# A change to a kernel

A Trainium2 kernel in raw Bass. Each change is traced through the code before it is run; then its result is given, and at the end why.

## The inputs

From the reference program:

~~~python
D_MODEL = 1024
BATCH = 1
SEQ = 256
DEPTH = 2
GRID_W = 64
CTX_LEN = 256
N_MIXERS = 2
N_HEADS = 16
HEAD_DIM = D_MODEL // N_HEADS
NA_KH = 8
NA_KW = 16
NA_QCB = NA_KW
NA_KCB = 2 * NA_KW
WA_KV_HEADS = 4
WA_GROUPS = N_HEADS // WA_KV_HEADS
WA_WINDOW = 128
WA_BLOCK = 128
D_FF = 2816
FFN_RES = 0.5
ROPE_BASE = 10000.0
N_MOD = 9
ALPHA = (2 * DEPTH) ** 0.25
BETA = (8 * DEPTH) ** -0.25
LN_EPS = 1e-5
NEG_INF = -1e30
N_NA_LAYERS = (DEPTH + 1) // 2
N_WA_LAYERS = DEPTH // 2
EPS = 1e-6
FFN_DIM = 1408
Q_BLOCK = 128
SB_HEADS = 4
SB_HEAD_DIM = 64
SB_WIDTH = SB_HEADS * SB_HEAD_DIM
ML_HEADS = 4
ML_HEAD_DIM = 128
ML_WIDTH = ML_HEADS * ML_HEAD_DIM
ML_CHUNK = 128
ML_CONV = 4
ML_FORGET_BIAS_LO = 3.0
ML_FORGET_BIAS_HI = 6.0
MLA_HEADS = 4
MLA_NOPE = 64
MLA_ROPE = 32
MLA_QK = MLA_NOPE + MLA_ROPE
MLA_V = 64
MLA_WIDTH = MLA_HEADS * MLA_V
MLA_Q_RANK = 256
MLA_KV_RANK = 128
ROPE_THETA = 10000.0
N_BRANCH = 3
N_IN = sum(w for _, w in SEGMENTS)
_drawn_inputs = setup_inputs
def setup_inputs(seed=0):
    out = dict(first_inputs(seed))
    for name, value in second_inputs(seed + 1).items():
        if name != "x":
            out[name + "_2"] = value
    return out
def setup_inputs(seed=0):
    import zlib
    import numpy as np
    out = dict(_drawn_inputs(seed))
    spreads = {}
    factors = {'b_mod': 4.81,
     'na_rpb': 8.0,
     'wa_sinks': 8.0,
     'ffn1_norm_2': 4.368,
     'mix_norm_2': 3.165,
     'ml_conv_b_2': 50.69,
     'ml_out_norm_2': 7.252,
     'mla_q_norm_2': 8.0,
     'mla_kv_norm_2': 8.0,
     'mla_q_gain_2': 8.0,
     'mla_k_gain_2': 8.0,
     'ffn2_norm_2': 5.486}
    for name, (base, spread) in spreads.items():
        noise = np.random.default_rng([zlib.crc32(name.encode()), seed]).standard_normal(out[name].shape)
        drawn = base * np.exp(spread * noise) if base else spread * noise
        out[name] = __import__('jax').numpy.asarray(drawn.astype(out[name].dtype))
    for name, factor in factors.items():
        out[name] = (out[name] * factor).astype(out[name].dtype)
    return out
~~~

## The kernel

This version passes the check below. Parts that the changes do not touch are left out, as marked.

~~~python
from contextlib import ExitStack
import numpy as np
import concourse.bass as bass
from concourse import mybir
P = 128
D = 1024
KC = D // P
S = 256
T2 = 2 * S
FF = 2816
HALF = FF // 2
FC = HALF // P
# ... lines 13 to 22 left out
START_CHUNKS = 2 * KC
# ... lines 24 to 35 left out
class Tally:
    def __init__(self, sem, name, book):
        self.sem, self.name, self.book, self.n = sem, name, book, 0
    def up(self, label=None):
        self.n += 1
        if label is not None:
            self.book[(self.name, label)] = self.n
        return self.sem, 1
    def here(self):
        return self.sem, self.n
    def at(self, *label):
        label = label[0] if len(label) == 1 else label
        if (self.name, label) not in self.book:
            self.book.setdefault("missing", set()).add((self.name, label))
        return self.sem, self.book.get((self.name, label), 1)
def columns(*widths):
    at, out = 0, {}
# ... lines 53 to 56 left out
CONST1, N_CONST1 = columns(("ident", P), ("mean1024", P), ("na_mask", GRID_W), ("rope_perm", P),
# ... lines 58 to 68 left out
def const_arrays():
# ... lines 70 to 73 left out
        at, n = cols[name]
# ... lines 75 to 78 left out
    put(c1, CONST1, "mean1024", np.full((P, P), 1 / 1024))
# ... lines 80 to 125 left out
def plan():
# ... lines 127 to 133 left out
    for j, what in enumerate("qkv"):
# ... lines 135 to 150 left out
    for ph in phases.values():
        ph.u0 = u
        u += ph.n
    return phases
def build(nc, A, book):
# ... lines 156 to 165 left out
    banks = ctx.enter_context(nc.psum_tensor("banks", [P, 8, 512], F32))
# ... lines 167 to 170 left out
    squares = sb("squares", [P, 2, T2])
    sums = sb("sums", [P, 2, T2])
# ... lines 173 to 175 left out
    var = sums[:, 0]
# ... lines 177 to 242 left out
    def probs(n, side):
        return (scaled, sums)[n % 2][:, side]
# ... lines 245 to 249 left out
    na_bias = (squares, mod_slot[:, 0].rearrange("p (a b) -> p a b", a=2))
    window_tables = mod_slot[:, 0]
    assert N_CONSTW == D
    def c(name):
        table, cols = next((t, n) for t, n in ((k1, CONST1), (window_tables, CONSTW), (k2, CONST2)) if name in n)
        at, n = cols[name]
        return table[:, at:at + n]
    def vec2(l, name, k=0, n=1):
        at = VEC2[name][0] + k
# ... lines 259 to 279 left out
    PE_, ACT_, DVE_, POOL_ = tally("pe_step"), tally("act_step"), tally("dve_step"), tally("pool_step")
# ... lines 281 to 283 left out
    def plus(x, k, it):
        return x if it is None else x + k * it
# ... lines 286 to 293 left out
    def split_hi(act, u, it=None, early=False):
        if u >= n_units or (it is None and u in split_early and not early):
            return
        act.wait_ge(landed[u % 2], plus(16 * (u // 2 + 1), 16, it))
        if u >= 2:
            act.wait_ge(product, plus(2 * (u - 1), 4, it))
        act.copy(whi[u % 2][:, 0:unit_size[u]], raw[u % 2][:, 0:unit_size[u]]).then_inc(hi_done, 1)
    def split_lo(dve, u, it=None, early=False):
        if u >= n_units or (it is None and u in split_early and not early):
            return
        n = unit_size[u]
        dve.wait_ge(hi_done, plus(u + 1, 2, it))
        dve.tensor_tensor(wlo[u % 2][:, 0:n], raw[u % 2][:, 0:n], whi[u % 2][:, 0:n].bitcast(F32),
                          ALU.subtract).then_inc(lo_done, 1)
    def sweep(e, ph, one, tail=0):
# ... lines 309 to 326 left out
    def feature_major(pe, u, half, chunks, x_hi, x_lo, T, out=None, arrived=None):
        out = banks[:, bank(u, half), 0:T] if out is None else out
        for n, k in enumerate(chunks):
            if arrived is not None:
# ... lines 331 to 373 left out
    def mod_products(dve, n, it=None, source=None, ready=None):
        source_of_start = source is not None
        source = mod_slot[:, n % 2] if source is None else source
        ready = (mod_landed[n % 2], plus(16 * ((n - START_CHUNKS) // 2 + 1), 32, it)) if ready is None else ready
        dve.wait_ge(*ready)
        flat_mods = mods[:].rearrange("p l m v -> p (l m v)")
        junk = squares[:].rearrange("p a b -> p (a b)")
        for v in range(2):
# ... lines 382 to 384 left out
            dve.scalar_tensor_tensor(junk, source, 1.0, crow[:, v], ALU.mult, ALU.mult,
                                     accum_out=flat_mods[:, bass.ds(2 * n + v + 8 * it, 1)] if it is not None
# ... lines 387 to 415 left out
    def mod_start_dve(dve):
        dve.wait_ge(*ACT_.at("c silu"))
        for n in range(KC):
            mod_products(dve, n, None, shift_start[:, n % START_SLOTS],
                         (shift_landed[n % START_SLOTS], 16 * (n // START_SLOTS + 1)))
            if n == KC - 2:
                split_lo(dve, 0)
        dve.wait_ge(inputs_loaded, 16 * N_INPUTS)
        ag, ab = VEC1["ln_g"][0], VEC1["ln_b"][0]
        dve.tensor_scalar(gA[:].rearrange("p s k -> p (s k)"), v1[:, ag:ag + 6 * KC], ALPHA, None, ALU.mult)\
            .then_inc(*DVE_.up())
        dve.tensor_scalar(bA[:].rearrange("p s k -> p (s k)"), v1[:, ab:ab + 6 * KC], ALPHA, None, ALU.mult)\
            .then_inc(*DVE_.up())
        vectors_dve(dve, (0, 1), "in", 0)
    def vectors_dve(dve, chunks, *parts):
        ag, ab = VEC1["ln_g"][0], VEC1["ln_b"][0]
        first, last = chunks[0] * KC, (chunks[-1] + 1) * KC
        mv = mods[:].rearrange("p l m v -> p (l m) v")[:, first:last]
        at = VEC1["b_mod"][0]
        bias = v1[:, at + first:at + last].rearrange("p (m o) -> p m o", o=1)
        dve.wait_ge(mod_done, 2 * (last - KC))
        if first == 0:
            dve.wait_ge(*PE_.at("scale columns"))
            scales = banks[:, 6, 0:2 * KC].rearrange("p (m v) -> p m v", v=2)
        for v in range(2):
            if first == 0:
                for a, sums_ in ((0, mv[:, 0:KC, v:v + 1]), (KC, scales[:, :, v:v + 1])):
                    dve.tensor_tensor(mv[:, a:a + KC, v:v + 1], sums_, bias[:, a:a + KC], ALU.add)\
                        .then_inc(*DVE_.up())
                continue
            dve.tensor_tensor(mv[:, :, v:v + 1], mv[:, :, v:v + 1], bias, ALU.add).then_inc(*DVE_.up())
        dve.wait_ge(*DVE_.here())
        for what, s in zip(parts[0::2], parts[1::2]):
            l, j = s // 3, s % 3
            for v in range(2):
                s1, s0 = vS1[:, s, :, v], vS0[:, s, :, v]
                g, b = (v1[:, a + KC * (s - 1):a + KC * s] for a in (ag, ab)) if s else (None, None)
                if s == 6:
                    dve.tensor_copy(s1, g).then_inc(*DVE_.up())
                    dve.tensor_copy(s0, b).then_inc(*DVE_.up())
                    continue
                shift, scale, gated_by = (mods[:, l, (3 * j + m) * KC:(3 * j + m + 1) * KC, v] for m in range(3))
                if what == "gate":
                    dve.tensor_scalar(vG[:, s, :, v], gated_by, 1.0 if j == 1 else 0.5, None, ALU.mult)\
                        .then_inc(*DVE_.up())
                    continue
                dve.tensor_scalar(s1, scale, 1.0, None, ALU.add).then_inc(*DVE_.up())
                dve.wait_ge(*DVE_.here())
                if s == 0:
                    dve.tensor_copy(s0, shift).then_inc(*DVE_.up(("shift", v)))
                    continue
                dve.tensor_tensor(s0, b, s1, ALU.mult).then_inc(*DVE_.up())
                dve.wait_ge(*DVE_.here())
                dve.tensor_tensor(s0, s0, shift, ALU.add).then_inc(*DVE_.up())
                dve.tensor_tensor(s1, s1, g, ALU.mult).then_inc(*DVE_.up())
        dve.wait_ge(*DVE_.here())
    VECTORS_AFTER = {
        "L0.ffn0.in0": ((2, 3), ("gate", 0)), "L0.ffn0.in1": ((4, 5), ("in", 1, "gate", 1)),
        "L0.v": ((6, 7, 8), ("in", 2, "gate", 2)), "L0.ffn1.in0": ((9, 10), ("in", 3)),
        "L0.ffn1.in1": ((11, 12), ("gate", 3)), "L1.ffn0.in0": ((13, 14), ("in", 4, "gate", 4)),
        "L1.ffn0.in1": ((15, 16, 17), ("in", 5, "gate", 5, "in", 6))}
    def vectors_after(dve, name):
        if name in VECTORS_AFTER:
            chunks, parts = VECTORS_AFTER[name]
            vectors_dve(dve, chunks, *parts)
    def start_act(act):
        act.dma_start(c_cols[:], A["c_cols"]).then_inc(c_cols_loaded, 16)
        for k in range(START_SLOTS):
            scale_load(act, k)
        act.wait_ge(c_cols_loaded, 16)
        act.activation(c_cols[:], c_cols[:], ACT.Silu).then_inc(*ACT_.up("c columns"))
        act.wait_ge(crow_loaded, 16)
        act.activation(crow[:], crow[:], ACT.Silu).then_inc(*ACT_.up("c silu"))
        for k in range(START_SLOTS, KC):
            scale_load(act, k)
        split_hi(act, 0)
        act.wait_ge(*PE_.at("scale rows"))
        for half in range(2):
            act.copy(scale_rows()[:, half * T2:(half + 1) * T2], banks[0:2, 4 + half, :])\
                .then_inc(*ACT_.up("scale rows"))
        split_hi(act, 1, early=True)
    def kinds(T):
        return ((0, 0, S), (1, S, T2)) if T == T2 else ((0, 0, S),)
    def squares_act(act, s, T, source, ccs):
        for cc in ccs:
            act.wait_ge(*source(cc))
            if cc >= 2:
# ... lines 503 to 509 stand in the diff
                    pool.tensor_copy(sums[:, 0, 0:T], h[:, 0, 0:T]).then_inc(*POOL_.up(("sum", s, cc)))
                else:
                    pool.wait_ge(*POOL_.at("sum", s, cc - 1))
                    pool.tensor_tensor(sums[:, 0, 0:T], sums[:, 0, 0:T], h[:, cc, 0:T], ALU.add)\
                        .then_inc(*POOL_.up(("sum", s, cc)))
            pool.wait_ge(*ACT_.at("sq", s, cc))
            if cc == 0:
                pool.tensor_copy(sums[:, 1, 0:T], squares[:, 0, 0:T]).then_inc(*POOL_.up(("sq sum", s, cc)))
            else:
                pool.wait_ge(*POOL_.at("sq sum", s, cc - 1))
# ... lines 520 to 555 stand in the diff
            .then_inc(*DVE_.up(("centred", s, cc)))
    def layer_input_act(act, s, T, ready, scale, shift, x_hi, src=None):
        for cc in range(KC):
            if ready is not None:
                act.wait_ge(*ready(cc))
            x = h[:, cc] if src is None else src(cc)
            for kind, a, b in kinds(T):
                args = dict(scale=scale(cc, kind)) | ({} if shift is None else dict(bias=shift(cc, kind)))
                act.activation(x_hi[:, cc, a:b], x[:, a:b], ACT.Identity, **args)\
                    .then_inc(*ACT_.up(("u hi", s, cc)))
            if shift is None:
                continue
            if cc >= 2:
                act.wait_ge(*DVE_.at("u", s, cc - 2))
            act.activation(full_u[:, cc % 2, 0:S], x[:, 0:S], ACT.Identity, scale=scale(cc, 0),
                           bias=shift(cc, 0)).then_inc(*ACT_.up(("full", s, cc)))
    def full_ctx_pool(pool, s):
        for cc in range(KC):
            pool.wait_ge(*(DVE_.at("n", s, cc) if s else DVE_.at("shift", 1)))
            if cc >= 2:
                pool.wait_ge(*DVE_.at("u", s, cc - 2))
            pool.tensor_scalar(full_u[:, cc % 2, S:T2], h[:, cc, S:T2], vS1[:, s, cc, 1:2], vS0[:, s, cc, 1:2],
                               ALU.mult, ALU.add).then_inc(*POOL_.up(("full", s, cc)))
    def low_dve(dve, s, T, cc, x_hi, x_lo):
        dve.wait_ge(*ACT_.at("full", s, cc))
        if T == T2:
            dve.wait_ge(*POOL_.at("full", s, cc))
        dve.tensor_tensor(x_lo[:, cc, 0:T], full_u[:, cc % 2, 0:T], x_hi[:, cc, 0:T].bitcast(F32),
                          ALU.subtract).then_inc(*DVE_.up(("u", s, cc)))
    def normed(cc):
        return (scaled, full_u)[cc // 2 % 2][:, cc % 2]
    def low2_dve(dve, s, l, name, cc, x_hi, x_lo):
        dve.wait_ge(*ACT_.at("u hi", s, cc))
        dve.scalar_tensor_tensor(x_lo[:, cc, 0:S], normed(cc)[:, 0:S], vec2(l, name, cc),
                                 x_hi[:, cc, 0:S].bitcast(F32), ALU.mult, ALU.subtract)\
            .then_inc(*DVE_.up(("u", s, cc)))
    def residual_pool(pool, s, T):
        if s < 5:
            full_ctx_pool(pool, s)
            pool.wait_ge(*POOL_.at("full", s, KC - 1))
        for cc in range(KC):
            pool.wait_ge(*ACT_.at("full", s, cc))
            if s == 0:
                pool.tensor_scalar(h[:, cc, 0:T], h[:, cc, 0:T], ALPHA, None, ALU.mult)\
                    .then_inc(*POOL_.up(("h", s, cc)))
            else:
                pool.tensor_scalar(h[:, cc, 0:T], h[:, cc, 0:T], gA[:, s - 1, cc:cc + 1],
                                   bA[:, s - 1, cc:cc + 1], ALU.mult, ALU.add).then_inc(*POOL_.up(("h", s, cc)))
    def last_evicted(ph):
        return lambda cc: (evicted, ph.u0 + cc // 2 + 1)
    def scale1(s):
        return lambda cc, kind: vS1[:, s, cc, kind:kind + 1]
# ... lines 608 to 615 stand in the diff
            if cc < KC:
# ... lines 617 to 626 stand in the diff
            layer_input_act(act, s, T, lambda cc: DVE_.at("n", s, cc), scale1(s), shift1(s), uhi)
            return
        for cc in range(KC):
            act.wait_ge(*DVE_.at("n", s, cc))
            act.activation(h[:, cc, 0:T], h[:, cc, 0:T], ACT.Identity, scale=vS1[:, s, cc, 0:1],
                           bias=vS0[:, s, cc, 0:1]).then_inc(*ACT_.up(("h", s, cc)))
    FOLDED = {7: (0, "ffn1_norm"), 9: (0, "ffn2_norm"), 10: (1, "ffn1_norm"), 12: (1, "ffn2_norm")}
    def folded_hi_act(act, s, cc):
        l, name = FOLDED[s]
        act.activation(u2hi[:, cc, 0:S], h[:, cc, 0:S], ACT.Identity, scale=vec2(l, name, cc))\
            .then_inc(*ACT_.up(("u hi", s, cc)))
    def folded_lo_dve(dve, s, cc):
        l, name = FOLDED[s]
        dve.wait_ge(*ACT_.at("u hi", s, cc))
        dve.scalar_tensor_tensor(u2lo[:, cc, 0:S], h[:, cc, 0:S], vec2(l, name, cc),
                                 u2hi[:, cc, 0:S].bitcast(F32), ALU.mult, ALU.subtract)\
            .then_inc(*DVE_.up(("u", s, cc)))
# ... lines 644 to 650 stand in the diff
        dve.tensor_tensor(vX0[:], vS0[:, s, :, 0], gain, ALU.mult).then_inc(*DVE_.up(("vX", s)))
        centre_dve(dve, s, S)
        dve.wait_ge(*ACT_.at("rstd", s))
        for cc in range(KC + 1):
            if cc < KC:
# ... lines 656 to 663 stand in the diff
                dve.tensor_scalar(h[:, k, 0:S], h[:, k, 0:S], vS1[:, s, k, 0:1], vS0[:, s, k, 0:1],
# ... lines 665 to 672 stand in the diff
            act.wait_ge(*DVE_.at("n", s, cc))
# ... lines 674 to 680 stand in the diff
                if cc >= 4:
                    dve.wait_ge(*DVE_.at("u", s, cc - 4))
                dve.tensor_tensor(normed(cc)[:, 0:S], h[:, cc, 0:S], rstd[:, 0:S], ALU.mult)\
# ... lines 684 to 689 stand in the diff
                        x_hi, src=normed)
    seen, at = {}, 0
    for name, ph in phases.items():
        if ".in" in name:
            seen[name] = at
            at += ph.n
    WIDE = dict(hi=fhi, lo=flo, a=silu_a, full=hidden)
    NARROW = dict(hi=f2hi, lo=f2lo, a=silu_a2, full=hidden2)
    folded_seen, at = {}, 0
    for name in ("M0.ffn0.in0", "M0.ffn1.in0", "M1.ffn0.in0", "M1.ffn1.in0"):
        folded_seen[name] = at
        at += phases[name].n
    def folded_in_act(act, name, buf):
        ph = phases[name]
        def one(u, i, it):
            f, g = seen[name] + u - ph.u0, folded_seen[name] + u - ph.u0
            if u == ph.u0:
                split_hi(act, u + 1)
            act.wait_ge(f_scaled, plus(g + 1, 2, it))
            act.activation(buf["a"][:, u % 2, 0:S], buf["a"][:, u % 2, 0:S], ACT.Silu).then_inc(f_silu, 1)
            if it is not None or u + 1 < ph.u0 + ph.n:
                split_hi(act, u + 2, it)
            act.wait_ge(f_full, plus(g + 1, 2, it))
            act.copy(buf["hi"][:, i, 0:S], buf["full"][:, u % 2, 0:S]).then_inc(f_hi, 1)
        sweep(act, ph, one, 2)
    def folded_in_dve(dve, name, s, buf):
        ph = phases[name]
        def one(u, i, it):
            f, g = seen[name] + u - ph.u0, folded_seen[name] + u - ph.u0
            if u == ph.u0:
                split_lo(dve, u + 1)
                dve.wait_ge(*ACT_.at("rstd", s))
            dve.wait_ge(product, plus(2 * u + 1, 4, it))
            if f >= 2:
                dve.wait_ge(f_split, plus(f - 1, 2, it))
            dve.tensor_tensor(buf["a"][:, u % 2, 0:S], banks[:, bank(u, 0), 0:S], rstd[:, 0:S], ALU.mult)                .then_inc(f_scaled, 1)
            dve.wait_ge(product, plus(2 * u + 2, 4, it))
            dve.tensor_tensor(buf["full"][:, u % 2, 0:S], banks[:, bank(u, 1), 0:S], rstd[:, 0:S], ALU.mult)                .then_inc(evicted, 1)
            dve.wait_ge(evicted, plus(u + 1, 2, it))
            dve.wait_ge(f_silu, plus(f + 1, 2, it))
            dve.tensor_tensor(buf["full"][:, u % 2, 0:S], buf["a"][:, u % 2, 0:S], buf["full"][:, u % 2, 0:S],
                              ALU.mult).then_inc(f_full, 1)
            if it is not None or u + 1 < ph.u0 + ph.n:
                split_lo(dve, u + 2, it)
            dve.wait_ge(f_hi, plus(f + 1, 2, it))
            dve.tensor_tensor(buf["lo"][:, i, 0:S], buf["full"][:, u % 2, 0:S],
                              buf["hi"][:, i, 0:S].bitcast(F32), ALU.subtract).then_inc(f_split, 1)
        sweep(dve, ph, one, 2)
    def ffn_in_pe(pe, name, s, T, x_hi, x_lo):
        ph = phases[name]
        def one(u, i, it):
            if ph in after_norm and u == ph.u0:
                first_unit(pe, ph, s, x_hi, x_lo, T)
                if s in FOLDED:
                    means_pe(pe, s, S, None)
                return
            start_unit(pe, u, it)
            for half in range(2):
                feature_major(pe, u, half, range(KC), x_hi, x_lo, T).then_inc(product, 1)
        sweep(pe, ph, one)
    def ffn_in_act(act, name, T, buf):
        ph = phases[name]
        def one(u, i, it):
            f = seen[name] + u - ph.u0
            split_hi(act, u + 1, it)
            act.wait_ge(product, plus(2 * u + 1, 4, it))
            if u >= 2:
                act.wait_ge(evicted, plus(u - 1, 2, it))
            act.activation(buf["a"][:, u % 2, 0:T], banks[:, bank(u, 0), 0:T], ACT.Silu).then_inc(f_silu, 1)
            act.wait_ge(evicted, plus(u + 1, 2, it))
            act.copy(buf["hi"][:, i, 0:T], buf["full"][:, u % 2, 0:T]).then_inc(f_hi, 1)
        sweep(act, ph, one)
    def ffn_in_dve(dve, name, T, buf):
        ph = phases[name]
        def one(u, i, it):
            f = seen[name] + u - ph.u0
            split_lo(dve, u + 1, it)
            dve.wait_ge(product, plus(2 * u + 2, 4, it))
            dve.wait_ge(f_silu, plus(f + 1, 2, it))
            if f >= 2:
                dve.wait_ge(f_split, plus(f - 1, 2, it))
            dve.tensor_tensor(buf["full"][:, u % 2, 0:T], buf["a"][:, u % 2, 0:T], banks[:, bank(u, 1), 0:T],
                              ALU.mult).then_inc(evicted, 1)
            dve.wait_ge(f_hi, plus(f + 1, 2, it))
            dve.tensor_tensor(buf["lo"][:, i, 0:T], buf["full"][:, u % 2, 0:T],
                              buf["hi"][:, i, 0:T].bitcast(F32), ALU.subtract).then_inc(f_split, 1)
            if it is not None and name in MOD_FIRST:
                for n in range(2):
                    mod_products(dve, MOD_FIRST[name] + 2 * ((u - ph.u0) % 2) + n, it)
        sweep(dve, ph, one)
        vectors_after(dve, name)
    def ffn_out_pe(pe, name, T, buf):
        ph, before = phases[name], seen[name.replace("out", "in")]
        for i in range(ph.n):
            start_unit(pe, ph.u0 + i)
            for half in range(2):
                feature_major(pe, ph.u0 + i, half, range(FC), buf["hi"], buf["lo"], T,
                              arrived=(lambda k: (f_split, before + k + 1)) if i + half == 0 else None)\
                    .then_inc(product, 1)
    def out_pe(pe, name, T, x_hi, x_lo, arrived):
        ph = phases[name]
        for i in range(ph.n):
            start_unit(pe, ph.u0 + i)
            for half in range(2):
                feature_major(pe, ph.u0 + i, half, range(KC), x_hi, x_lo, T,
                              arrived=arrived if i + half == 0 else None).then_inc(product, 1)
    def out_act(act, name, s=None, T=None):
        ph = phases[name]
        for i in range(ph.n):
            split_hi(act, ph.u0 + i + 1)
            if s in FOLDED:
# ... lines 801 to 808 stand in the diff
            u = ph.u0 + i
            split_lo(dve, u + 1)
            if s in FOLDED and i:
                for cc in (2 * i - 2, 2 * i - 1):
                    folded_lo_dve(dve, s, cc)
            for half in range(2):
                cc = 2 * i + half
                dve.wait_ge(product, 2 * u + half + 1)
                if ready is not None:
                    dve.wait_ge(*ready(cc))
                for kind, a, b in kinds(T):
                    ins = dve.scalar_tensor_tensor(h[:, cc, a:b], banks[:, bank(u, half), a:b], gated_by(cc, kind),
                                                   h[:, cc, a:b], ALU.mult, ALU.add)
            ins.then_inc(evicted, 1)
            if name in MOD_FIRST:
                for n in range(2):
                    mod_products(dve, MOD_FIRST[name] + 2 * i + n)
        if s in FOLDED:
            for cc in (KC - 2, KC - 1):
                folded_lo_dve(dve, s, cc)
            split_lo(dve, TAKES[s].u0 + 1, early=True)
    def gate1(s):
        return lambda cc, kind: vG[:, s, cc, kind:kind + 1]
    def block1_ffn(engine, e, tag, s, T):
        after = dict(s=s + 1, T=T)
        if engine == "pe":
            for half in range(2):
                ffn_in_pe(e, f"{tag}.in{half}", s, T, uhi, ulo)
                ffn_out_pe(e, f"{tag}.out{half}", T, WIDE)
            means_pe(e, s + 1, T, last_evicted(phases[f"{tag}.out1"]))
        if engine == "act":
            for half in range(2):
                ffn_in_act(e, f"{tag}.in{half}", T, WIDE)
                out_act(e, f"{tag}.out{half}", **(after if half else {}))
        if engine == "dve":
            for half in range(2):
                ffn_in_dve(e, f"{tag}.in{half}", T, WIDE)
                out_dve(e, f"{tag}.out{half}", T, gate1(s),
                        last_evicted(phases[f"{tag}.out0"]) if half else lambda cc: POOL_.at("h", s, cc))
        if engine == "pool":
            for part in ("in0", "out0", "in1"):
                if f"{tag}.{part}" in MOD_FIRST:
                    mod_loads(e, f"{tag}.{part}")
            sums_pool(e, s + 1, T, last_evicted(phases[f"{tag}.out1"]), True)
    def score_bank(n, side):
        return 4 * (n % 2) + side
    def attention_pe(pe, tag, steps):
        def scores(n):
            if n >= 2:
                pe.wait_ge(*ACT_.at(tag, "exp", n - 2))
            for side, t in enumerate(steps[n]["tiles"]):
                pe.matmul(banks[:, score_bank(n, side), 0:steps[n]["n"]], t["q"], t["k"], start=True, stop=True)\
                    .then_inc(*PE_.up((tag, "scores", n)))
        def transposes(n):
            w = steps[n]["n"]
            if n >= 1:
                pe.wait_ge(*ACT_.at(tag, "probs_t", n - 1))
            for side in range(2):
                pe.wait_ge(*DVE_.at(tag, "probs", n, side))
                for j in range(w // P):
                    mm = pe.transpose(banks[:, 2 + side, j * P:(j + 1) * P], probs(n, side)[:, j * P:(j + 1) * P],
                                      ident)
                mm.then_inc(*PE_.up((tag, "transposed", n, side)))
        def values(n):
            t = steps[n]
            pe.wait_ge(*ACT_.at(tag, "probs_t", n))
            if t["first"] and t["group"] >= 2:
                pe.wait_ge(*DVE_.at(tag, "out", t["group"] - 2))
            last = t["n"] // P - 1
            for j in range(last + 1):
                for side, tile in enumerate(t["tiles"]):
                    p0, a = tile["at"]
                    mm = pe.matmul(banks[p0:p0 + HD, 6 + t["group"] % 2, a:a + P], tile["v"][j],
                                   probs_t(n, side, t["most"])[:, j * P:(j + 1) * P],
                                   start=(j == 0), stop=(j == last))
            mm.then_inc(*PE_.up((tag, "values", n)))
        N = len(steps)
        scores(0)
        scores(1)
        for n in range(N + 1):
# ... lines 889 to 894 left out
    def attention_act(act, tag, steps, y_hi):
        N = len(steps)
        for n in range(N + 2):
            if n < N:
                w = steps[n]["n"]
                for side, t in enumerate(steps[n]["tiles"]):
# ... lines 901 to 907 left out
                    if t["sink"] is not None:
# ... lines 909 to 919 left out
            if n >= 2 and steps[n - 2]["last"]:
# ... lines 921 to 925 left out
    def attention_max_dve(dve, tag, n, side, t):
# ... lines 927 to 930 left out
        if t["added"] is None:
            dve.tensor_reduce(nmax, sc, AX.X, ALU.max, negate=True).then_inc(*DVE_.up((tag, "max", n, side)))
            return
        if t["added ready"] is not None:
            dve.wait_ge(*t["added ready"])
        w = t["added"].shape[-1]
        part = sc[:, 0:w]
        floor = NEG if t["sink"] is None else t["sink"]
# ... lines 939 to 951 left out
    def attention_dve(dve, tag, steps, y_hi, y_lo):
        N = len(steps)
        for n in range(N + 3):
            if n < N:
                dve.wait_ge(*PE_.at(tag, "scores", n))
                for side, t in enumerate(steps[n]["tiles"]):
                    attention_max_dve(dve, tag, n, side, t)
            if 1 <= n <= N:
                m = n - 1
                for side, t in enumerate(steps[m]["tiles"]):
# ... lines 962 to 964 left out
                    if t["sink"] is not None:
# ... lines 966 to 972 left out
            if n >= 3 and steps[n - 3]["last"]:
# ... lines 974 to 982 left out
    def na_steps():
        steps = []
        for ck in range(KC):
            for t in range(4):
                k0 = 0 if t < 2 else S
                tiles = []
                for side in range(2):
# ... lines 990 to 994 left out
                    tiles[-1]["added ready"] = POOL_.at("bias", hd) if t == 0 else None
                steps.append(step(tiles, group=ck, chunk=ck, first=(t == 0), last=(t == 3), width=T2, most=T2))
        return steps
    def wa_steps():
        steps = []
        for ck in range(KC):
            for t in range(2):
                tiles = []
                for side in range(2):
# ... lines 1004 to 1009 left out
                    tiles[-1]["added ready"] = None
                steps.append(step(tiles, group=ck, chunk=ck, first=(t == 0), last=(t == 1), width=S, most=T2))
        return steps
    def qkv_pe(pe, tag, s, Tq):
        for what, T in (("q", Tq), ("k", T2)):
# ... lines 1015 to 1023 left out
        ph = phases[f"{tag}.v"]
# ... lines 1025 to 1032 left out
    def qkv_act(act, tag, Tq):
        for what, T, dst, scale in (("q", Tq, qT, HD ** -0.5), ("k", T2, kT, 1.0)):
            ph = phases[f"{tag}.{what}"]
            for i in range(ph.n):
                u = ph.u0 + i
                split_hi(act, u + 1)
# ... lines 1039 to 1042 left out
        ph = phases[f"{tag}.v"]
        for i in range(ph.n):
            u = ph.u0 + i
            split_hi(act, u + 1)
# ... lines 1047 to 1051 left out
    def qkv_dve(dve, tag):
        for what in "qkv":
            name = f"{tag}.{what}"
            ph = phases[name]
            for i in range(ph.n):
                split_lo(dve, ph.u0 + i + 1)
# ... lines 1058 to 1062 left out
        ph = phases[f"{tag}.v"]
# ... lines 1064 to 1072 left out
    def wa_rope_dve(dve):
        qkv_done(dve, "L1")
        dve.wait_ge(window_loaded, 16)
        for j in range(10):
            x = qT[:, j, 0:S] if j < KC else kT[:, j - KC, 0:S]
            t = squares[:, j % 2, 0:S]
# ... lines 1079 to 1083 left out
    def bias_pool(pool):
# ... lines 1085 to 1092 left out
        for ck in range(KC):
            for side in range(2):
                pool.wait_ge(bias_loaded[ck % 2][side], 16 * (ck // 2 + 1))
                bias = na_bias[ck % 2][:, side, :].rearrange("p (r c) -> p r c", c=GRID_W)
                pool.tensor_tensor(bias, bias, mask, ALU.add).then_inc(*POOL_.up(("bias", 2 * ck + side)))
# ... lines 1098 to 1103 left out
    def early(l, k):
# ... lines 1105 to 1113 left out
    sT, w_buf, n_buf = squares, scaled, sums
# ... lines 1115 to 1127 left out
    def sb_bufs(r):
        def pair(ap):
            return ap.rearrange("p (a b) -> p a b", a=2)
        buffers = ((squares[:, :, 0:384], sums[:, :, 0:384], scaled[:, :, 0:384]),
# ... lines 1132 to 1228 left out
    def ml_k_tokens_pe(pe, l):
        z_evicted(pe, l, 11)
        for hd in range(4):
            mm = pe.transpose(banks[:, early(l, 0), hd * P:(hd + 1) * P], mlqk[:, 4 + hd, 0:P], ident)
        mm.then_inc(*PE_.up(("ml k tokens", l)))
    def ml_state_pe(pe, l):
        pe.wait_ge(*ACT_.at("ml k end", l))
        pe.wait_ge(*ACT_.at("mla q scale", l))
        for hd in range(4):
            kd = full_u[:, 0, hd * P:(hd + 1) * P]
            pe.matmul(banks[:, early(l, 0), hd:hd + 1], kd, c("ones")[:, 0:1], start=True, stop=True)
            mm = pe.matmul(banks[:, early(l, 1), hd * P:(hd + 1) * P], kd, mlv[:, 0, hd * P:(hd + 1) * P], start=True, stop=True)
# ... lines 1241 to 1249 left out
    def ml_inter_pe(pe, l):
        q = mlqk[:, 0:4]
        pe.wait_ge(*ACT_.at("ml state", l))
        for hd in range(4):
            mm = pe.matmul(banks[:, early(l, 0), hd * P:(hd + 1) * P], q[:, hd, P:S], full_u[:, 1, hd * P:(hd + 1) * P],
                           start=True, stop=True)
        mm.then_inc(*PE_.up(("ml inter", l)))
        for hd in range(4):
            pe.matmul(banks[:, early(l, 1), 8 + hd:9 + hd], q[:, hd, P:S], slot(ABS)[:, hd:hd + 1], start=True, stop=True)
        for j in range(8):
            mm = pe.matmul(banks[:, early(l, 1), j:j + 1], flat(sT)[:, j * P:(j + 1) * P], c("ones")[:, 0:1],
# ... lines 1261 to 1292 left out
    def ml_k_end_act(act, l):
        act.wait_ge(*ACT_.at("ml exps", l))
        act.wait_ge(*PE_.at("ml k tokens", l))
        for hd in range(4):
            act.activation(full_u[:, 0, hd * P:(hd + 1) * P], banks[:, early(l, 0), hd * P:(hd + 1) * P], ACT.Copy,
                           scale=slot(EXPS)[:, hd:hd + 1]).then_inc(*ACT_.up(("ml k end", l)))
    def ml_state_act(act, l):
        act.wait_ge(*PE_.at("ml state", l))
        act.copy(full_u[:, 1, :], banks[:, early(l, 1), :]).then_inc(*ACT_.up())
        act.copy(slot(ABS)[:, 0:4], banks[:, early(l, 0), 0:4]).then_inc(*ACT_.up(("ml state", l)))
    def ml_inter_act(act, l):
        act.wait_ge(*PE_.at("ml inter", l))
        for hd in range(4):
            act.activation(flat(n_buf)[:, (4 + hd) * P:(5 + hd) * P], banks[:, early(l, 0), hd * P:(hd + 1) * P], ACT.Copy,
                           scale=slot(EXPS)[:, 4 + hd:5 + hd]).then_inc(*ACT_.up(("ml inter", l)))
    def ml_squares_act(act, l):
        act.wait_ge(*DVE_.at("ml sum", l))
# ... lines 1310 to 1322 left out
    def conv_dve(dve, l, j):
        for tap in range(4):
            for cc in (2 * j, 2 * j + 1):
                x, w = conv_in[:, cc, tap:tap + S], vec2(l, "conv_w", 8 * tap + cc)
                if tap == 0:
                    dve.wait_ge(*POOL_.at("conv pad", l))
# ... lines 1329 to 1346 left out
        tt, up = dve.tensor_tensor, DVE_.up
# ... lines 1348 to 1379 left out
    def ml_sum_dve(dve, l):
# ... lines 1381 to 1383 left out
        dve.tensor_tensor(nb, banks[:, 7, :], nb, ALU.add).then_inc(*DVE_.up(("ml sum", l)))
    def ml_den_dve(dve, l):
        tt, up = dve.tensor_tensor, DVE_.up
# ... lines 1387 to 1389 left out
        dve.tensor_copy(den, banks[:, early(l, 1), 0:12]).then_inc(*up())
# ... lines 1391 to 1432 left out
    def mla_ms_pe(pe, l):
        pe.wait_ge(*ACT_.at("mla latent squares", l))
# ... lines 1435 to 1456 left out
    def mla_q_scale_pe(pe, l):
        z_evicted(pe, l, 11)
        for t in range(2):
            out = banks[:, early(l, 1), 4 * t:4 * t + 4]
# ... lines 1461 to 1467 left out
    def mla_q_rope_pe(pe, l):
        pe.wait_ge(*ACT_.at("mla q squares", l))
# ... lines 1470 to 1479 left out
    def mla_k_ms_pe(pe, l):
        z_evicted(pe, l, 12)
        pe.wait_ge(*ACT_.at("mla k squares", l))
# ... lines 1483 to 1486 left out
    def mla_latent_squares_act(act, l):
        z_evicted(act, l, Z_KV)
        act.activation(flat(mix_a)[:, 0:S], ckv, ACT.Square).then_inc(*ACT_.up(("mla latent squares", l)))
# ... lines 1490 to 1509 left out
    def mla_q_act(act, l):
# ... lines 1511 to 1513 left out
        act.activation(q_squares[0:QK], q, ACT.Square).then_inc(*ACT_.up(("mla q squares", l)))
    def mla_q_scale_act(act, l):
        act.wait_ge(*PE_.at("mla q scale", l))
        act.activation(slot(QSCALE), banks[:, early(l, 1), 0:8], ACT.Ln, scale=float(QK), bias=c("mla_eps")).then_inc(*ACT_.up())
        act.wait_ge(*ACT_.here())
        act.activation(slot(QSCALE), slot(QSCALE), ACT.Exp, scale=-0.5).then_inc(*ACT_.up(("mla q scale", l)))
    def mla_k_squares_act(act, l):
        act.wait_ge(*PE_.at("mla k", l))
        act.activation(k_squares[0:HD], heads(bank_row[0:HD, 4 * 512:6 * 512]), ACT.Square)\
            .then_inc(*ACT_.up(("mla k squares", l)))
# ... lines 1524 to 1541 left out
    def mla_q_rope_dve(dve, l):
        turned = heads(flat(squares))[0:QK]
# ... lines 1544 to 1559 left out
    def mla_out(l, pair):
        return early(l, 0) if pair else 5
# ... lines 1562 to 1639 left out
    def mix_pe(pe, l, s):
        ph = phases[f"M{l}.z"]
        for i in range(ph.n):
            u = ph.u0 + i
            if i == 0:
                first_unit(pe, ph, s, u2hi, u2lo, S)
                continue
# ... lines 1647 to 1705 left out
    def mix_act(act, l):
        ph = phases[f"M{l}.z"]
        act.preload_act_table_set("natural_log_exp_and_others")
        for i in range(ph.n):
            u = ph.u0 + i
            split_hi(act, u + 1)
# ... lines 1712 to 1733 left out
            if i == 12:
                act.preload_act_table_set("natural_log_exp_and_others")
# ... lines 1736 to 1738 left out
            if i in (2, Z_MLV, Z_MLV + 1):
                continue
# ... lines 1741 to 1786 left out
    def mix_dve(dve, l):
        ph = phases[f"M{l}.z"]
        for i in range(ph.n):
            u = ph.u0 + i
            split_lo(dve, u + 1)
# ... lines 1792 to 1855 left out
    def mix_pool(pool, l):
        ph = phases[f"M{l}.ffn0.out0"]
# ... lines 1858 to 1860 left out
        pool.memset(conv_in[:, :, 0:3], 0.0).then_inc(*POOL_.up(("conv pad", l)))
# ... lines 1862 to 1866 left out
    def rope_tables_dve(dve):
        ang, turns, red = sums[0:QK, 0, 0:S], sums[0:QK, 1, 0:S], (squares[0:QK, 0, 0:S], squares[0:QK, 1, 0:S])
        up, TURN, MAGIC = DVE_.up, 2 * np.pi, float(1.5 * 2 ** 23)
# ... lines 1870 to 1877 left out
        for j, quarter in enumerate((0.0, 0.25)):
# ... lines 1879 to 1896 left out
    def rope_tables_act(act):
        act.wait_ge(*DVE_.at("reduced"))
        act.activation(rope_s[:], squares[0:QK, 0, 0:S], ACT.Sin).then_inc(*ACT_.up())
        act.activation(rope_c[:], squares[0:QK, 1, 0:S], ACT.Sin).then_inc(*ACT_.up("rope tables"))
    def merge_pe(pe, l):
        ph = phases[f"M{l}.merge"]
        merge_waits(pe, l)
        for i in range(ph.n):
            u = ph.u0 + i
            start_unit(pe, u)
            for half in range(2):
                if i % 4 < 3:
                    feature_major(pe, u, half, range(KC), u2hi, u2lo, S).then_inc(product, 1)
                    continue
# ... lines 1911 to 1915 left out
    def merged_act(act, l, g):
        for half in range(2):
            act.wait_ge(*POOL_.at("merged", l, g, half))
            act.copy(mhi[:, 2 * g + half, :], gated[:, half, 0, :]).then_inc(*ACT_.up(("merged hi", l, g, half)))
    def merge_act(act, l):
        ph = phases[f"M{l}.merge"]
        for i in range(ph.n):
            u, g, j = ph.u0 + i, i // 4, i % 4
            split_hi(act, u + 1)
            if j == 1 and g:
                merged_act(act, l, g - 1)
            if j == 3:
                continue
# ... lines 1929 to 1942 left out
    def merge_dve(dve, l):
        ph = phases[f"M{l}.merge"]
        for i in range(ph.n):
            u, g, j = ph.u0 + i, i // 4, i % 4
            split_lo(dve, u + 1)
            if j == 1 and g:
                merged_dve(dve, l, g - 1)
            if j < 3:
                continue
# ... lines 1952 to 1964 left out
    def merge_pool(pool, l):
        ph = phases[f"M{l}.merge"]
        for g in range(4):
            for half in range(2):
# ... lines 1969 to 1972 left out
                pool.tensor_tensor(gated[:, half, 0, :], gated[:, half, 0, :], gated[:, half, 1, :], ALU.add)\
                    .then_inc(*POOL_.up())
                pool.wait_ge(*POOL_.here())
                pool.tensor_tensor(gated[:, half, 0, :], gated[:, half, 0, :], gated[:, half, 2, :], ALU.add)\
                    .then_inc(*POOL_.up(("merged", l, g, half)))
# ... lines 1978 to 1986 left out
        for name, ph in phases.items():
# ... lines 1988 to 1992 left out
    def _(pe):
# ... lines 1994 to 1999 left out
        means_pe(pe, 2, T2, last_evicted(phases["L0.wo"]))
# ... lines 2001 to 2007 left out
        means_pe(pe, 5, S, last_evicted(phases["L1.wo"]))
# ... lines 2009 to 2020 left out
    def _(act):
# ... lines 2022 to 2042 left out
        squares_act(act, 7, S, lambda cc: DVE_.at("h", 6, cc), range(KC))
# ... lines 2044 to 2060 left out
    def _(dve):
        mod_start_dve(dve)
        for cc in range(KC):
            low_dve(dve, 0, T2, cc, uhi, ulo)
            if cc == 1:
                split_lo(dve, 1, early=True)
# ... lines 2067 to 2070 left out
        out_dve(dve, "L0.wo", T2, gate1(1), lambda cc: POOL_.at("h", 1, cc))
# ... lines 2072 to 2079 left out
        out_dve(dve, "L1.wo", S, gate1(4), lambda cc: POOL_.at("h", 4, cc))
# ... lines 2081 to 2097 left out
    def _(pool):
# ... lines 2099 to 2106 left out
        sums_pool(pool, 2, T2, last_evicted(phases["L0.wo"]), True)
# ... lines 2108 to 2114 left out
        sums_pool(pool, 5, S, last_evicted(phases["L1.wo"]), True)
# ... lines 2116 to 2136 left out
def lay_out(a):
# ... lines 2138 to 2190 left out
    for l in range(2):
        pad = np.zeros(P, np.float32)
        q_gain, k_gain = (np.concatenate([n[k][l], pad[QK:]]) for k in ("mla_q_gain_2", "mla_k_gain_2"))
        parts = [n["ffn1_norm_2"][l], n["mix_norm_2"][l], n["ffn2_norm_2"][l], packed[l, 0:256], packed[l, 256:512],
# ... lines 2195 to 2197 left out
        vec.append(np.concatenate([by_partition(x) for x in parts], 1))
# ... lines 2199 to 2222 left out
~~~

## The check

Each version is built for the chip and then run in the instruction-level simulator with its race detector on. The run must end, and the outputs must be finite and agree with the reference within bounds. A version can fail by a data race, a semaphore race, a deadlock, NaN or inf, wrong values, a read of memory that it has not written, or a refusal by the build. The simulator fills memory that was never written with NaN and refuses most reads of bytes that still belong to an earlier tile.

## Change 1, to the kernel above

~~~diff
--- before.py
+++ after.py
@@ -503,7 +503,7 @@
                 act.wait_ge(*POOL_.at("sq sum", s, cc - 2))
             act.activation(squares[:, cc % 2, 0:T], h[:, cc, 0:T], ACT.Square).then_inc(*ACT_.up(("sq", s, cc)))
     def sums_pool(pool, s, T, source, mean):
-        for cc in range(KC - 2):
+        for cc in range(KC - 1):
             if mean:
                 pool.wait_ge(*source(cc))
                 if cc == 0:
@@ -520,36 +520,40 @@
                 pool.tensor_tensor(sums[:, 1, 0:T], sums[:, 1, 0:T], squares[:, cc % 2, 0:T], ALU.add)\
                     .then_inc(*POOL_.up(("sq sum", s, cc)))
     def means_pe(pe, s, T, source):
-        def means(bank_, parts):
-            for n, (ready, x) in enumerate(parts):
-                pe.wait_ge(*ready)
-                mm = pe.matmul(banks[:, bank_, 0:T], c("mean1024"), x, start=(n == 0), stop=(n == len(parts) - 1))
-            return mm
-        last = (KC - 2, KC - 1)
+        def mean_of(bank_, summed, x, ready):
+            pe.matmul(banks[:, bank_, 0:T], c("mean1024"), summed, start=True, stop=False)
+            pe.wait_ge(*ready)
+            return pe.matmul(banks[:, bank_, 0:T], c("mean1024"), x, start=False, stop=True)
         if source is not None:
-            means(4, [(POOL_.at("sum", s, KC - 3), sums[:, 0, 0:T])] + [(source(cc), h[:, cc, 0:T]) for cc in last])
-        means(5, [(POOL_.at("sq sum", s, KC - 3), sums[:, 1, 0:T])]
-              + [(ACT_.at("sq", s, cc), squares[:, cc % 2, 0:T]) for cc in last]).then_inc(*PE_.up(("means", s)))
+            pe.wait_ge(*POOL_.at("sum", s, KC - 2))
+            mean_of(4, sums[:, 0, 0:T], h[:, KC - 1, 0:T], source(KC - 1)).then_inc(*PE_.up(("mean", s)))
+        pe.wait_ge(*POOL_.at("sq sum", s, KC - 2))
+        mean_of(5, sums[:, 1, 0:T], squares[:, (KC - 1) % 2, 0:T], ACT_.at("sq", s, KC - 1))\
+            .then_inc(*PE_.up(("means", s)))
     TAKES = {s: ph for s, ph in zip([x for x in range(6)] + list(range(7, 13)), after_norm)}
     def rstd_act(act, s, T, mean):
-        if s in TAKES and s != 7:
+        if s in FOLDED and s != 7:
             split_hi(act, TAKES[s].u0 + 1, early=True)
-        act.preload_act_table_set("natural_log_exp_and_others")
-        act.wait_ge(*PE_.at("means", s))
         if mean:
+            act.wait_ge(*PE_.at("mean", s))
             act.activation(var[:, 0:T], banks[:, 4, 0:T], ACT.Square).then_inc(*ACT_.up(("mean2", s)))
             act.wait_ge(*DVE_.at("var", s))
             act.activation(var[:, 0:T], var[:, 0:T], ACT.Ln, bias=c("ln_eps")).then_inc(*ACT_.up())
         else:
+            act.wait_ge(*PE_.at("means", s))
             act.activation(var[:, 0:T], banks[:, 5, 0:T], ACT.Ln, bias=c("rms_eps")).then_inc(*ACT_.up())
         act.wait_ge(*ACT_.here())
         act.activation(rstd[:, 0:T], var[:, 0:T], ACT.Exp, scale=-0.5).then_inc(*ACT_.up(("rstd", s)))
+    CENTRED_FIRST, CENTRED_EARLY = 2, 4
     def centre_dve(dve, s, T):
         dve.wait_ge(*ACT_.at("mean2", s))
+        for cc in range(CENTRED_FIRST):
+            centre_chunk(dve, s, T, cc)
+        dve.wait_ge(*PE_.at("means", s))
         dve.tensor_tensor(var[:, 0:T], banks[:, 5, 0:T], var[:, 0:T], ALU.subtract).then_inc(*DVE_.up())
         dve.wait_ge(*DVE_.here())
         dve.tensor_scalar(var[:, 0:T], var[:, 0:T], 0.0, None, ALU.max).then_inc(*DVE_.up(("var", s)))
-        for cc in range(KC // 2):
+        for cc in range(CENTRED_FIRST, CENTRED_EARLY):
             centre_chunk(dve, s, T, cc)
     def centre_chunk(dve, s, T, cc):
         dve.tensor_tensor(h[:, cc, 0:T], h[:, cc, 0:T], banks[:, 4, 0:T], ALU.subtract)\
@@ -608,8 +612,6 @@
     def shift1(s):
         return lambda cc, kind: vS0[:, s, cc, kind:kind + 1]
     def norm1_dve(dve, s, T):
-        if s in TAKES:
-            split_lo(dve, TAKES[s].u0 + 1, early=True)
         centre_dve(dve, s, T)
         dve.wait_ge(*ACT_.at("rstd", s))
         for cc in range(KC + 1):
@@ -617,10 +619,12 @@
                 dve.wait_ge(*DVE_.at("centred", s, cc))
                 dve.tensor_tensor(h[:, cc, 0:T], h[:, cc, 0:T], rstd[:, 0:T], ALU.mult)\
                     .then_inc(*DVE_.up(("n", s, cc)))
-            if cc < KC // 2:
-                centre_chunk(dve, s, T, cc + KC // 2)
+            if cc < KC - CENTRED_EARLY:
+                centre_chunk(dve, s, T, cc + CENTRED_EARLY)
             if cc and s < 6:
                 low_dve(dve, s, T, cc - 1, uhi, ulo)
+        if s in TAKES:
+            split_lo(dve, TAKES[s].u0 + 1, early=True)
     def norm1_act(act, s, T):
         rstd_act(act, s, T, True)
         if s < 6:
@@ -644,7 +648,6 @@
     def last_norm1_dve(dve, s):
         l, name = FOLDED[s + 1]
         at = VEC2[name][0]
-        split_lo(dve, TAKES[s + 1].u0 + 1, early=True)
         gain = v2[:, l, at:at + KC]
         dve.wait_ge(vec2_loaded, 16)
         dve.tensor_tensor(vX1[:], vS1[:, s, :, 0], gain, ALU.mult).then_inc(*DVE_.up())
@@ -656,8 +659,8 @@
                 dve.wait_ge(*DVE_.at("centred", s, cc))
                 dve.tensor_tensor(h[:, cc, 0:S], h[:, cc, 0:S], rstd[:, 0:S], ALU.mult)\
                     .then_inc(*DVE_.up(("n", s, cc)))
-            if cc < KC // 2:
-                centre_chunk(dve, s, S, cc + KC // 2)
+            if cc < KC - CENTRED_EARLY:
+                centre_chunk(dve, s, S, cc + CENTRED_EARLY)
             if cc:
                 k = cc - 1
                 dve.wait_ge(*ACT_.at("u hi", s + 1, k))
@@ -665,8 +668,8 @@
                                   ALU.mult, ALU.add).then_inc(*DVE_.up(("h", s, k)))
                 dve.wait_ge(*DVE_.at("h", s, k))
                 folded_lo_dve(dve, s + 1, k)
+        split_lo(dve, TAKES[s + 1].u0 + 1, early=True)
     def last_norm1_act(act, s):
-        split_hi(act, TAKES[s + 1].u0 + 1, early=True)
         rstd_act(act, s, S, True)
         act.wait_ge(*DVE_.at("vX", s))
         for cc in range(KC):
@@ -674,7 +677,6 @@
             act.activation(u2hi[:, cc, 0:S], h[:, cc, 0:S], ACT.Identity, scale=vX1[:, cc:cc + 1],
                            bias=vX0[:, cc:cc + 1]).then_inc(*ACT_.up(("u hi", s + 1, cc)))
     def norm2_dve(dve, s, l, name, x_hi, x_lo):
-        split_lo(dve, TAKES[s].u0 + 1, early=True)
         dve.wait_ge(*ACT_.at("rstd", s))
         for cc in range(KC + 1):
             if cc < KC:
@@ -684,6 +686,7 @@
                     .then_inc(*DVE_.up(("n", s, cc)))
             if cc:
                 low2_dve(dve, s, l, name, cc - 1, x_hi, x_lo)
+        split_lo(dve, TAKES[s].u0 + 1, early=True)
     def norm2_act(act, s, l, name, x_hi):
         rstd_act(act, s, S, False)
         layer_input_act(act, s, S, lambda cc: DVE_.at("n", s, cc), lambda cc, kind: vec2(l, name, cc), None,
@@ -801,8 +804,16 @@
                 for cc in (2 * i, 2 * i + 1):
                     act.wait_ge(*last_evicted(ph)(cc))
                     folded_hi_act(act, s, cc)
-            if s is not None:
+            if s is None:
+                continue
+            if i < ph.n - 1:
                 squares_act(act, s, T, last_evicted(ph), (2 * i, 2 * i + 1))
+                continue
+            act.preload_act_table_set("natural_log_exp_and_others")
+            squares_act(act, s, T, last_evicted(ph), (KC - 2,))
+            if s not in FOLDED:
+                split_hi(act, (TAKES[s] if s in TAKES else TAKES[s + 1]).u0 + 1, early=True)
+            squares_act(act, s, T, last_evicted(ph), (KC - 1,))
     def out_dve(dve, name, T, gated_by, ready, s=None):
         ph = phases[name]
         for i in range(ph.n):
~~~

### Trace

1. Hunks in order.
 - `sums_pool` runs cc 0..6 (was 0..5), touching `sums[:, 0]`, `sums[:, 1]` and `squares[:, cc % 2]`.
 - `means_pe` uses two matmuls per bank (4, then 5) and adds the PE label `("mean", s)`.
 - `rstd_act` takes the mean on the new label, loses its table preload, and keeps its early `split_hi` only for folded s other than 7.
 - `centre_dve` centres chunks 0,1 before waiting on `means`, and chunks 2,3 after `var`.
 - `norm1_dve`, `last_norm1_dve` and `norm2_dve` move the early `split_lo` to their end, and the second centring range is written `KC - CENTRED_EARLY`.
 - `last_norm1_act` drops its `split_hi`.
 - `out_act` at its last unit does preload, square 6, early `split_hi` for unfolded s, square 7.

2. Pool sums. For cc=0, `sums` is copied. For cc=3, Pool waits sum 2 and adds `h[:, 3]`. For cc=6, it waits `source(6)`, adds `h[:, 6]`, waits `("sq", s, 6)` and adds `squares[:, 0]`. PE adds `h[:, 7]` and `squares[:, 1]`. Every chunk is counted once: 7 + 1 = 8 = KC, against 6 + 2 before. The mean is unchanged.

3. Does the squares ring still hold? ACT square 6 waits sq sum 4 and square 7 waits sq sum 5. Slot 0 (chunk 6) is now read by Pool, slot 1 (chunk 7) by PE. PE waits sq sum 6 before its bank 5 group and sq 7 before its second matmul. So `means` implies that both slots are free, including for the later junk writes of `mod_products`. DVE waits `means` directly, or `rstd`, which follows it.

4. Could PE write bank 4 too early, since `source(6)` is no longer waited on PE? `last_evicted` gives `u0 + cc // 2 + 1`, which is u0+4 for both chunks 6 and 7. PE waits sum 6, and Pool issued that only after evicted reached u0+4. The first bank 4 matmul therefore starts later than before. For bank 5, sq sum 6 likewise follows sq sum 5. Both groups use start=True then stop=True in their own 2 KiB bank, so the clearing of one leaves the other alone, as the Trainium skill's PSUM page describes zero regions.

5. `var` is `sums[:, 0]`. ACT now writes it while PE may still work on bank 5. Who reads `sums[:, 0]` then? Pool's last write, sum 6, precedes PE's matmul. PE's read belongs to the matmul before the one carrying `mean`, and the TensorE page says matmuls complete in program order. The bank 5 group reads `sums[:, 1]`, a different range, and Pool's remaining sq sum 6 also touches only `sums[:, 1]`. The overwrite is ordered.

6. Chunks 0 and 1 of `h` are centred in place before `means`. Readers of raw `h`: Pool sums 0..6 (finished before PE `mean`), PE on `h[:, 7]` (finished at `mean`), and ACT squares 0..7. The squares stand earlier on the ACT queue, and their increments on the same tally lie below the `mean2` value that DVE waits for. The bank 5 matmuls read no `h`. No reader remains.

7. Bank conflicts: during early centring DVE reads bank 4. ACT's read of bank 4 has ended at `mean2`, and PE is only in bank 5. DVE reads bank 5 after its added `dve.wait_ge(*PE_.at("means", s))`. `var` is subtracted after both `mean2` and `means`; the `dve.wait_ge(*DVE_.here())` and the wait on `("var", s)` remain. Closed.

8. Centring indices: 0,1, then 2,3, then cc+4 for cc<4, giving 4..7. Each chunk is done once, with its `centred` label written before the wait that uses it. CENTRED_EARLY = 4 = KC // 2, so the interleaving with `n` and `low_dve`, and hence bank 4's last use relative to the next phase's inputs, is as before.

9. Does ACT still split every unit once and in order? Let N be the next phase's first unit. At i=3, `split_hi(act, ph.u0 + i + 1)` is N; after square 6 comes N+1 with early=True. For s=6 the target is `TAKES[7]`, replacing the removed call in `last_norm1_act`. For s = 1..5, 8, 11 it is `TAKES[s]`, replacing the call in `rstd_act`. For s = 9, 10, 12 `rstd_act` keeps it, and 7 is still skipped. The calls for L0.wo and L1.wo stand in left-out ACT lines; `out_act` is the only printed source of squares apart from s=7's explicit call, so s=2 and 5 depend on it receiving s. The deciding arguments are not printed.

10. Could that `split_hi` block square 7 for ever? It waits `product` 2*(N+1-1) = 2N, i.e. all units through N-1. Square 6 already waited for unit N-1's eviction, so this is met. Its load reuses the raw slot of unit N-1, whose lo split DVE did before that product. Nothing printed makes a weight load wait for square 7. The write to `whi` slot (N+1)%2 follows PE's last read of unit N-1.

11. DVE's late `split_lo` of N+1 waits `hi_done` N+2, an ACT step already issued before the norm. `wlo` is free through the same product wait. `low_dve` waits on ACT and Pool `full`, whose back waits are on DVE `u`; none waits for unit N+1's lo. Even if the left-out `first_unit` body wanted it, DVE would reach the split without waiting for PE there. The following phase's `split_lo(u+1)` is skipped through `split_early`, so `lo_done` stays in unit order. Folded s other than 7 keep the call at the end of `out_dve`.

12. Deadlock over the norm: PE `mean` needs Pool sum 6; Pool sum 6 follows sq sum 5, needing ACT square 5; all squares precede `rstd_act`. DVE needs `mean2`, then `means`, which needs squares 6 and 7 and Pool. ACT Ln needs `var`. The chain has no back edge.

13. No-mean path: `source` None gives only bank 5, and ACT waits `means`, whose label is still made. No path asks for `("mean", s)` with None: block ends and the two wo calls pass `last_evicted` for s = 1..6.

14. Table preload: Square and copy run between it and Ln; `mix_act` also follows the same preload with Square work. The ScalarE page says the back end puts a load before each activation that needs one, so s=7 without its own preload still gets correct tables. `FOLDED` is defined after `rstd_act` but before any call to it.

15. Weighing: the riskiest new access is DVE centring `h[:, 0:2]` while PE still forms bank 5; it is closed by `pe.wait_ge(*POOL_.at("sum", s, KC - 2))` ahead of `mean`, and by `dve.wait_ge(*ACT_.at("mean2", s))`. The residual doubt is the unprinted wo arguments of step 9, which could only surface as a hang. The forecast is a pass.

Verdict before the run: it passes the check (chance of passing: 88 in 100).

### Result

The version passed the check. It also gave the right result on a Trainium2 chip.

## Why change 1 passed

A near version failed with a data race:

~~~text
PsumBankConflict: PSUM bank conflict (core 0): Activation READ(banks) and the earlier DVE READ(banks) both use PSUM bank 4, partitions 0-31, and nothing orders them: the earlier instruction is DVE instruction #224 and engine Activation is only synchronized with DVE instructions through #221.
Prior Instruction I-17828 : DVE TensorTensor out=[dt.float32@h_set+1024:[[4096, 128], [1, 512]]] in=[dt.float32@h_set+1024:[[4096, 128], [1, 512]], dt.float32@banks_set+2048:[[4096, 128], [1, 512]]] op=AluOpType.subtract  update:S[dve_step]++1
[cut]
~~~

From that version to this one:

~~~diff
--- before.py
+++ after.py
@@ -545,11 +545,10 @@
         act.wait_ge(*ACT_.here())
         act.activation(rstd[:, 0:T], var[:, 0:T], ACT.Exp, scale=-0.5).then_inc(*ACT_.up(("rstd", s)))
-    CENTRED_FIRST, CENTRED_EARLY = 3, 5
+    CENTRED_FIRST, CENTRED_EARLY = 2, 4
     def centre_dve(dve, s, T):
-        dve.wait_ge(*PE_.at("mean", s))
+        dve.wait_ge(*ACT_.at("mean2", s))
         for cc in range(CENTRED_FIRST):
             centre_chunk(dve, s, T, cc)
         dve.wait_ge(*PE_.at("means", s))
-        dve.wait_ge(*ACT_.at("mean2", s))
         dve.tensor_tensor(var[:, 0:T], banks[:, 5, 0:T], var[:, 0:T], ALU.subtract).then_inc(*DVE_.up())
         dve.wait_ge(*DVE_.here())
~~~

The tightest place is PSUM bank 4 at the start of `centre_dve`. ACT reads it in `act.activation(var[:, 0:T], banks[:, 4, 0:T], ACT.Square)`, and DVE reads it in every `centre_chunk`. Chunks 0 and 1 are now centred before `means`, so something must put them after ACT's read. That is `dve.wait_ge(*ACT_.at("mean2", s))`, standing first in `centre_dve`: the increment sits on ACT's read itself, so DVE enters bank 4 only once ACT has left it.

The near version began with `dve.wait_ge(*PE_.at("mean", s))` and took `mean2` only after the early chunks. PE's `mean` releases ACT and DVE together, and both then read bank 4 with nothing between them. The message names this pair: "Activation READ(banks) and the earlier DVE READ(banks) both use PSUM bank 4", the DVE one being a TensorTensor subtract on `h` with `banks_set+2048`, which is `centre_chunk`.

The rule comes from the message and from the Trainium skill's PSUM page: two engines on one bank and quadrant collide, reads against reads included. The other difference, `CENTRED_FIRST, CENTRED_EARLY` from 3, 5 to 2, 4, changes only how many chunks run early. The offset `h_set+1024` is chunk 2, which the new count by itself would move behind the near version's `mean2` wait, but chunks 0 and 1 would still read bank 4 unordered with ACT; only the moved wait orders them.

The trace in hindsight. Step 7 decided it: "ACT's read of bank 4 has ended at `mean2`" is exactly the order that the near version lacked. Step 15 ranked the `h` accesses as riskiest, yet quoted the same `mean2` wait as what closes them.

Step 15 is false in "which could only surface as a hang": by step 9's own account, `out_act` without s would leave out the squares as well, `.at` records a missing label in `book["missing"]`, and `kernel` asserts before the run that nothing is missing, so it would stop there.

Step 9 rested on the left-out wo arguments, and step 11 partly on the left-out body of `first_unit`. The pass shows neither stops this version in the simulator, and the chip's right result agrees.

To carry over. When one engine's work on a PSUM bank is moved ahead of a wait, check that the wait still in front of it covers every other engine's access to that bank, reads included, and not only the TensorE write that filled it.
